# A change to a kernel

A Trainium2 kernel in raw Bass. Each change is traced through the code before it is run; then its result is given, and at the end why.

## The inputs

From the reference program:

~~~python
D_MODEL = 1024
BATCH = 1
SEQ = 1024
DEPTH = 1
CHUNK = 64
QUERY_BLOCK = 128
FOX_HEAD_DIM = 64
N_FOX_HEADS = (D_MODEL // 2) // FOX_HEAD_DIM
D_FOX = N_FOX_HEADS * FOX_HEAD_DIM
GDN_HEAD_DIM = 128
N_GDN_HEADS = (D_MODEL // 2) // GDN_HEAD_DIM
D_GDN = N_GDN_HEADS * GDN_HEAD_DIM
D_MIX = D_FOX + D_GDN
CONV_K = 4
D_FF = 4 * D_MODEL
EPS = 1e-6
PROJ_SIZES = (D_FOX, D_FOX, D_FOX, N_FOX_HEADS, D_GDN, D_GDN, D_GDN, N_GDN_HEADS, N_GDN_HEADS, D_GDN)
D_PROJ = sum(PROJ_SIZES)
kernel_name = "fox_gdn_hymba_sandwich_block"
_drawn_inputs = setup_inputs
def setup_inputs(seed: int = 0) -> dict:
    key = jax.random.key(seed)
    ks = jax.random.split(key, 16)
    f32 = jnp.float32
    def gain(k, n):
        return 1.0 + 0.1 * jax.random.normal(k, (n,), f32)
    x = jax.random.normal(ks[0], (BATCH, SEQ, D_MODEL), f32)
    pre_mix_norm = gain(ks[1], D_MODEL)
    w_in = jax.random.normal(ks[2], (D_MODEL, D_PROJ), f32) * D_MODEL ** -0.5
    fox_f_bias = 3.0 + 0.5 * jax.random.normal(ks[3], (N_FOX_HEADS,), f32)
    fox_out_norm = gain(ks[4], FOX_HEAD_DIM)
    gdn_conv_w = jax.random.normal(ks[5], (CONV_K, 3 * D_GDN), f32) * CONV_K ** -0.5
    gdn_a_log = jnp.log(jax.random.uniform(ks[6], (N_GDN_HEADS,), f32, 1.0, 16.0))
    dt = jnp.exp(jax.random.uniform(ks[7], (N_GDN_HEADS,), f32, np.log(1e-3), np.log(1e-1)))
    gdn_dt_bias = dt + jnp.log(-jnp.expm1(-dt))
    gdn_out_norm = gain(ks[8], GDN_HEAD_DIM)
    w_out = jax.random.normal(ks[9], (D_MIX, D_MODEL), f32) * D_MIX ** -0.5
    post_mix_norm = gain(ks[10], D_MODEL)
    pre_mlp_norm = gain(ks[11], D_MODEL)
    w_up = jax.random.normal(ks[12], (D_MODEL, D_FF), f32) * D_MODEL ** -0.5
    w_down = jax.random.normal(ks[13], (D_FF, D_MODEL), f32) * D_FF ** -0.5
    post_mlp_norm = gain(ks[14], D_MODEL)
    return {"x": x, "pre_mix_norm": pre_mix_norm, "w_in": w_in, "fox_f_bias": fox_f_bias,
            "fox_out_norm": fox_out_norm, "gdn_conv_w": gdn_conv_w, "gdn_a_log": gdn_a_log,
            "gdn_dt_bias": gdn_dt_bias, "gdn_out_norm": gdn_out_norm, "w_out": w_out,
            "post_mix_norm": post_mix_norm, "pre_mlp_norm": pre_mlp_norm, "w_up": w_up,
            "w_down": w_down, "post_mlp_norm": post_mlp_norm}
def setup_inputs(seed=0):
    import zlib
    import numpy as np
    out = dict(_drawn_inputs(seed))
    spreads = {}
    factors = {}
    for name, (base, spread) in spreads.items():
        noise = np.random.default_rng([zlib.crc32(name.encode()), seed]).standard_normal(out[name].shape)
        drawn = base * np.exp(spread * noise) if base else spread * noise
        out[name] = __import__('jax').numpy.asarray(drawn.astype(out[name].dtype))
    for name, factor in factors.items():
        out[name] = (out[name] * factor).astype(out[name].dtype)
    return out
~~~

## The kernel

This version passes the check below. Parts that the changes do not touch are left out, as marked.

~~~python
from contextlib import ExitStack
import itertools
import concourse.bass as bass
from concourse import mybir
F32 = mybir.dt.float32
F32R = mybir.dt.float32r
BF16 = mybir.dt.bfloat16
ALU = mybir.AluOpType
ACT = mybir.ActivationFunctionType
AX_X = mybir.AxisListType.X
P = 128
SEQ = 1024
D = 1024
KT = D // P
NT = SEQ // P
HALF = SEQ // 2
# ... lines 17 to 40 left out
PAIR_KINDS = [("FV", 0), ("GZ", 0), ("GQ", 0), ("FQ", 0), ("GK", 0), ("FK", 0), ("GV", 0),
# ... lines 42 to 50 left out
HT = NT // 2
# ... lines 52 to 66 left out
FOX_CHUNKS = [(i, c) for i, (_, _, qb) in enumerate(FOX_TILES) for c in range(qb // 4 + 1)]
# ... lines 68 to 124 left out
def list_fox():
    for i, (_, _, qb) in enumerate(FOX_TILES):
# ... lines 127 to 214 left out
def sp_times(item, start, wire):
# ... lines 216 to 221 left out
    held, busy = {"fox": (3.2, 4.9), "g": (0.5, 2.2)}.get(item[1], (0.5, 1.12))
    wire = max(start + 2.3, wire) + busy
    return start + held, wire + 0.2, wire
def times_of(engine, item):
    if engine == "sp":
        held, lands, _ = sp_times(item, 0.0, 0.0)
# ... lines 228 to 241 left out
def fill_follows(p, what, g, lev):
    before = [reader((p, w, g, l)) for w, l in {
        "X": [("TX", lev - 1)] * (lev > BASE), "TX": [("X", lev), ("XR", lev - 1)],
        "XR": [] if lev < BASE else [("TX", lev)] if lev < LEVELS - 1 else [("X", lev), ("XR", lev - 1)],
        "W": [("XR", LEVELS - 1), ("k", 0)], "U": [("XR", LEVELS - 1), ("v", 0)]}.get(what, [])]
    if what in ("fv", "z", "k", "q", "v"):
        before.append(("sp", "load", what, p))
    elif what in ("N", "A"):
        before += [("sp", "load", w, p) for w in ("k", "q")[:1 if what == "N" else 2]]
    elif (what, lev) in (("X", BASE), ("XR", BASE - 1)):
# ... lines 252 to 265 left out
        before = FOX_CHUNKS[max(m - 2, 0)]
        return [("act", "exp", n)] + [("pe", "turn") + FOX_CHUNKS[m - 1]] * (m >= 1) + [(copied_by(*before), "copy") + before] * (m >= 2)
    if kind == "pv":
        before = [(copied_by(n, c), "copy", n, c), reader((FOX_TILES[n][0], "fv", 1, 0))]
# ... lines 270 to 272 left out
    before = [reader((n, w, c // HT, 0)) for w in "UA"] + [("pool", "qd", n), ("pool", "kd", (n, "k", 1, 0))]
# ... lines 274 to 276 left out
def act_follows(kind, n=None, c=0):
    if kind == "square":
        p, what, g, _ = n
# ... lines 280 to 284 left out
        before = norms_before("gdn", p - 2, 1) if what == "z" else last_state(p - 2) if what == "W" else []
# ... lines 286 to 301 left out
        before = divmod(NCHUNK * n + c - 1, NCHUNK)
# ... lines 303 to 312 left out
def dve_follows(kind, n, c=0):
    if kind in ("mean", "scale", "kb"):
        p, what, g, _ = n
# ... lines 316 to 324 left out
        before = [fill(*n)]
        if what == "v":
            before += [("pool", "power", (p, "k", g, 0))] + [fill(p - 1, "U", g, 0)] * (p >= 1)
        elif what in ("N", "A"):
# ... lines 329 to 341 left out
        before = FOX_TILES[n - 2][2] // 4
# ... lines 343 to 370 left out
def sp_follows(kind, what, n=0):
# ... lines 372 to 382 left out
    return [fill(n - 1, what, 1, 0)] + [fill(n - 1, w, 1, 0) for w in {"k": "NA", "q": "A"}.get(what, "")] + [("pool", "qd", n - 1)] * (what == "q")
# ... lines 384 to 390 left out
    after, way = {key: [] for key in before}, {}
# ... lines 392 to 424 left out
def plan():
    order = {engine: [item for item, _ in BEGUN[engine]] for engine in ENGINES}
    done = {(engine,) + item: t for engine in ENGINES for item, t in BEGUN[engine]}
    keys = [(engine,) + item for engine in ENGINES for item in ITEMS[engine] if (engine,) + item not in done]
    before = {key: follows(key) for key in keys}
# ... lines 430 to 447 left out
    while open_keys:
        read = {bank: FREE_FROM["act"] * (bank > 3) if key is None else done[bank_reader(key)] for bank, key in holder.items() if key is None or bank_reader(key) in done}
        bank = min(read, key=read.get) if read else None
# ... lines 451 to 490 left out
TAIL = numbered(TAILS)
MEAN = numbered([item[1] for item in ORDER["dve"] if item[0] == "tail_mean"])
NORM_SUM = numbered_of("dve", "mean")
K_SCALE = numbered_of("dve", "scale")
FOX_RR = numbered([tail for tail in MEAN if tail[0] == "fox"])
NORMS = [item[1:] for item in ORDER["dve"] if item[0] == "tail_norm"]
NORM = numbered(NORMS)
# ... lines 498 to 503 stand in the diff
    return (6, 7, 5, 4, 3) if f < IN_PRE else (1, 6, 7, 5, 2, 4, 3)
IN_SPLIT_ORDER, IN_UP_ORDER = list(IN_BEFORE), list(IN_BEFORE)
for _f in range(NPAIR):
    IN_SPLIT_ORDER += [(_f, i) for i in in_turns(_f)]
    IN_UP_ORDER += [(_f, i) for i in ((1, 6, 5, 7, 2, 4, 3) if _f == NPAIR - 1 else in_turns(_f))]
IN_UP, IN_SPLIT = numbered(IN_UP_ORDER), numbered(IN_SPLIT_ORDER)
def in_ring_of(f, i):
    if (f, i) in IN_BEFORE:
        return ("A", "X", "B", "A")[IN_BEFORE.index((f, i))]
    return {1: "A", 2: "B"}.get(i, i)
IN_RING_BEFORE, _user = {}, {}
for _n in IN_SPLIT_ORDER:
    IN_RING_BEFORE[_n] = _user.get(in_ring_of(*_n))
    _user[in_ring_of(*_n)] = _n
def in_splits_after(f, i):
    if f + 1 == NPAIR:
        return ()
    count, target = IN_SPLIT[(0, 3)], 0
    for g in range(f + 1):
        for j in in_turns(g):
            count = max(count, target)
            target = IN_SPLIT[(g + 1, j)] if (g + 1, j) not in IN_BEFORE else 0
            if (g, j) == (f, i):
                return IN_SPLIT_ORDER[count:max(count, target)]
# ... lines 528 to 540 left out
def build(nc, x, pre_mix_norm, w_in, fox_f_bias, fox_out_norm, gdn_conv_w, gdn_a_log,
# ... lines 542 to 548 left out
    with ExitStack() as ctx:
        def sem(name):
            return ctx.enter_context(nc.semaphore(name))
        ps = ctx.enter_context(nc.psum_tensor("ps", [P, 8 * 512], F32))
        def banks(first, count=1):
            return ps[:, first * 512:(first + count) * 512]
        def placed(name, at, shape, dt=F32):
            return nc.alloc_sbuf_tensor_at(name, shape, dt, offset=at)
        HK = KT // 2
# ... lines 558 to 573 left out
        x_ss = placed("x_ss", 146208, [P, NT])
# ... lines 575 to 580 left out
        x_in = [placed(f"x_in{s}", at, [P, D]) for s, at in enumerate((212928, 217024, 221120, 225216, 196544, 200640))]
        x_n = [placed(f"x_n{s}", 127232 + 4096 * s, [P, D]) for s in range(2)]
        x_sq = placed("x_sq", 135424, [P, D])
        pre_row = placed("pre_row", 139520, [P, D])
        gate_w = placed("gate_w", 163776, [P, KT, P])
        gate_w_hi = placed("gate_w_hi", 204736, [P, KT, P], F32R)
        gate_w_lo = placed("gate_w_lo", 208832, [P, KT, P], F32R)
        gate_y = placed("gate_y", 131328, [P, SEQ])
# ... lines 589 to 594 stand in the diff
        i_b22 = placed("i_b22", 94336, [P, HK, HALF])
        i_t1 = placed("i_t1", 102528, [P, HK, HALF])
        i_t3 = placed("i_t3", 110720, [P, HK, HALF])
        I_BT_AT = {6: 147392, 7: 163776, 5: 180160, 4: 196544, 3: 212928}
        i_bt_hi = {i: placed(f"i_bt_hi{i}", at, [P, HK, HALF], F32R) for i, at in I_BT_AT.items()}
        i_bt_lo = {i: placed(f"i_bt_lo{i}", at + 8192, [P, HK, HALF], F32R) for i, at in I_BT_AT.items()}
        i_bt_raw = {6: i_raw[:, 0:HK, :], 7: i_t3[:, :, :], 5: i_t1[:, :, :], 4: i_raw[:, HK:KT, :], 3: i_b22[:, :, :]}
        i_top = [placed(f"i_top{s}", 20608 + 4096 * s, [P, KT, P]) for s in range(2)]
# ... lines 603 to 669 left out
        gate_ps = banks(6, 2)
        turned_ps = banks(4)
        scan_ps, fox_s = banks(0), banks(4, 2)
        def fox_t(n):
            return banks(BANK[("pe", "turn") + FOX_CHUNKS[n]])
        def fox_o(i):
            return banks(BANK[("pe", "pv", i, 0)])
        def late_scan(h, c):
            return banks(BANK[("pe", "scan_o", h, c)])
        def bank(f):
            return banks(BANK[("pe", "fill", FILLS[f])])
# ... lines 681 to 686 left out
        def tokens(n):
            return slice(HALO + n * HALF, HALO + (n + 1) * HALF)
# ... lines 689 to 705 left out
        gate_w_loaded = sem("gate_w_loaded")
        group_loaded = [sem(f"group_loaded{s}") for s in range(18)]
        x_square = sem("x_square")
# ... lines 709 to 711 left out
        x_turned = sem("x_turned")
        x_hi = sem("x_hi")
        x_raw = sem("x_raw")
        x_lo = sem("x_lo")
# ... lines 716 to 720 left out
        gate_w_hi_ready = sem("gate_w_hi_ready")
# ... lines 722 to 760 left out
        v_new_ready = sem("v_new_ready")
        state_ready = sem("state_ready")
        o_read = sem("o_read")
        late_out = sem("late_out")
        k_hi_ready = sem("k_hi_ready")
        k_lo_ready = sem("k_lo_ready")
        q_hi_ready = sem("q_hi_ready")
        q_ready = sem("q_ready")
# ... lines 769 to 774 stand in the diff
        fox_read = sem("fox_read")
        gdn_square_done = sem("gdn_square_done")
        rr_ready = sem("rr_ready")
        norm_sum = sem("norm_sum")
        scale_step = sem("scale_step")
        tail_mean = sem("tail_mean")
        tail_power = sem("tail_power")
        z_normed = sem("z_normed")
# ... lines 783 to 793 left out
        BT_PARTS = (slice(0, 3 * P), slice(3 * P, 4 * P), slice(0, 4 * P))
        POST_ORDER = []
        for _f in range(NPAIR):
            if _f >= 1 and not pair_is_conv(_f - 1) and PAIR_KINDS[_f - 1][0] in ("GZ", "FQ"):
                POST_ORDER.append((_f - 1, 0))
            if _f >= 2 and pair_is_conv(_f - 2):
                POST_ORDER.append((_f - 2, 1))
            if _f >= 1 and not pair_is_conv(_f - 1) and PAIR_KINDS[_f - 1][0] in ("GZ", "FQ"):
                POST_ORDER.append((_f - 1, 1))
            if _f >= 1 and pair_is_conv(_f - 1):
                POST_ORDER.append((_f - 1, 0))
# ... lines 805 to 811 stand in the diff
            return 4 * f + I_S_ORDER.index(i) + 1
        def i_weights(f, i):
            top, bot = i_top[f % 2], i_bot[f % 2]
            if i == 1:
                return top[:, 0:HK, :]
            if i == 2:
                return top[:, HK:KT, :]
            if i == 4:
# ... lines 820 to 946 left out
        def mixed_banks(t):
            return banks(6, 2) if t == 1 else fox_s
        def m_high(t):
            return m_hi[t % 2] if t else m_first
        def out_banks(t):
            return banks(2 * (t % 2), 2)
# ... lines 953 to 961 left out
        UP, SPLIT = numbered(UP_ORDER), numbered(SPLIT_ORDER)
        def ring_of(f, i):
            if (f, i) in BEFORE:
                return ("A", "X", "B")[BEFORE.index((f, i)) % 3]
            return {1: "A", 2: "B"}.get(i, i)
        RING_BEFORE = {}
        ring_user = {}
        for n in SPLIT_ORDER:
            RING_BEFORE[n] = ring_user.get(ring_of(*n))
            ring_user[ring_of(*n)] = n
        def splits_after(f, i):
            if f + 1 == FP:
                return ()
            count, target = SPLIT[(0, 3)], 0
            for g in range(f + 1):
                for j in up_turns(g):
                    count = max(count, target)
                    target = SPLIT[(g + 1, j)] if (g + 1, j) not in BEFORE else 0
                    if (g, j) == (f, i):
                        return SPLIT_ORDER[count:max(count, target)]
# ... lines 982 to 989 left out
        def c_bank(f, which):
            return banks(4 * (f % 2) + "abcd".index(which))
# ... lines 992 to 1021 left out
        def d_bank(p, m):
            return banks(4 * SET_OF[p] + m)
        def wd_wait(eng, quadrant, kf):
            j = [q == quadrant and a <= kf < b for q, a, b in WD_GROUPS].index(True)
            eng.wait_ge(group_loaded[j], 32 if j < 2 * NT else 16)
# ... lines 1027 to 1044 left out
        def _(sp):
            def load_x(t):
                if t >= 6:
                    sp.wait_ge(x_normed, t - 5)
                sp.dma_start(x_in[t % 6][:, :], x[t * P:(t + 1) * P, :]).then_inc(group_loaded[t], 16)
# ... lines 1050 to 1066 left out
            sp.dma_start(gate_w[:, :, ROW_CUM:ROW_CUM + FOX_HEADS], w_in_k[:, :, FF:FF + FOX_HEADS]).then_inc(gate_w_loaded, 16)
            sp.dma_start(gate_w[:, :, ROW_BETA:ROW_BETA + GDN_HEADS], w_in_k[:, :, GB:GB + GDN_HEADS]).then_inc(gate_w_loaded, 16)
            sp.dma_start(gate_w[:, :, ROW_G:ROW_G + GDN_HEADS], w_in_k[:, :, GA:GA + GDN_HEADS]).then_inc(gate_w_loaded, 16)
# ... lines 1070 to 1098 left out
            def load_c(kind, h):
                if h >= 1:
                    for what in {"k": "kNA", "q": "qA"}.get(kind, kind):
# ... lines 1102 to 1143 left out
            def load_w_out(c):
# ... lines 1145 to 1149 left out
                sp.dma_start(w_out_raw[c % 7][:, :, :], w_out_k[:, :, c * P:(c + 1) * P]).then_inc(group_loaded[NT + c], 16)
# ... lines 1151 to 1187 left out
            def load_lanes(p):
                for g in range(2):
                    sp.wait_ge(dve_prep, DVE_PREP[("read", (p, "N", g, 0))])
                for b in range(NBLOCK):
                    rows = slice(BLOCK * b, BLOCK * (b + 1))
# ... lines 1193 to 1196 left out
            def store_lanes(p):
# ... lines 1198 to 1205 left out
                for b in range(NBLOCK):
                    rows = slice(BLOCK * b, BLOCK * (b + 1))
# ... lines 1208 to 1272 left out
            def store_act(f, i):
                tile = {4: c22[f % 2], 2: c21[f % 2], 1: c11[f % 3]}.get(i)
# ... lines 1275 to 1297 left out
            def load_wd(j):
# ... lines 1299 to 1306 left out
                sp.dma_start(wd[quadrant][:, a:b, :], w_down[(FP * r + a) * P:(FP * r + b) * P, c * HALF:(c + 1) * HALF]
                             .rearrange("(k p) n -> p k n", p=P)).then_inc(group_loaded[j], 16)
# ... lines 1309 to 1333 left out
                        sp.wait_ge(xn_stored[s], 16 * HT)
                    sp.dma_start(xn_top[:, :, :], xn_dram[0:HALF, :].rearrange("(t p) d -> p t d", p=P)).then_inc(late_loaded, 16)
                    sp.dma_start(xn_bot[:, :, :], xn_dram[HALF:SEQ, :].rearrange("(t p) d -> p t d", p=P)).then_inc(late_loaded, 16)
            for n in range(NT):
                t = final_tile(n)
                src = c_top[:, t, :] if t < HT else c_bot[:, t - HT, :]
                sp.wait_ge(final_ready, n + 1)
                sp.dma_start(out[t * P:(t + 1) * P, :], src).then_inc(stored, 16)
# ... lines 1342 to 1357 stand in the diff
                if IN_RING_BEFORE[n] is not None:
                    act.wait_ge(i_done, IN_UP[IN_RING_BEFORE[n]])
                elif r == 7:
                    act.wait_ge(x_turned, NT)
                elif r == 5:
                    act.wait_ge(x_bt_lo, I_BT[(6, 1)])
                elif r in (4, 3):
                    act.wait_ge(x_bt_lo, I_BT[(4, 2)])
                nc.scalar.activation(i_ring_hi[r][:, :, :], i_weights(f, i), ACT.Copy).then_inc(i_hi_ready, 1)
            def bt_hi_part(i, part):
# ... lines 1368 to 1373 left out
                elif i == 7:
                    act.wait_ge(x_lo, HT + tiles)
                else:
                    act.wait_ge(x_raw, HT + tiles)
# ... lines 1378 to 1381 left out
                nc.scalar.activation(i_bt_hi[i][:, :, cols], i_bt_raw[i][:, :, cols], ACT.Copy).then_inc(x_bt_hi, 1)
            def p1_out(f):
                after(act, f, 1)
                if f >= 3:
                    act.wait_ge(i_step, in_c(f - 3, "u2"))
                elif f == 2:
                    act.wait_ge(gate_dve, 4)
                    act.wait_ge(gate_act, 5)
                nc.scalar.activation(i_p1[f % 3][:, :], i_bank(f, "a"), ACT.Copy).then_inc(i_p1_copied, 1)
# ... lines 1391 to 1398 left out
            def c11_out(f):
                after(act, f, 2)
                side_free(f)
                nc.scalar.activation(o_top[f % 2][:, tokens(0)], i_bank(f, "a"), ACT.Copy).then_inc(i_c11_copied, 1)
            def tap0(f, s):
# ... lines 1404 to 1415 left out
                nc.scalar.activation(conv_y[s][:, :], side(f, s)[:, 0:SEQ], ACT.Copy, scale=conv_tap(f, s, 0)).then_inc(tap0_done, 1)
            def post(f, s):
                kind, _ = PAIR_KINDS[f]
                if pair_is_conv(f):
                    act.wait_ge(conv_step, conv_count(f, len(CONV_OPS) // 2 * (s + 1)))
                    nc.scalar.activation(conv_y[s][:, :], conv_y[s][:, :], ACT.Silu).then_inc(post_done, 1)
                    return
                act.wait_ge(i_step, in_c(f, "c12"))
                act.wait_ge(i_c11_copied, f + 1)
                tile = side(f, s)[:, HALO:HALO + SEQ]
                if kind == "GZ":
# ... lines 1427 to 1455 stand in the diff
                for i in (6, 7):
                    bt_hi_part(i, part)
            i_hi(0, 6)
            i_hi(0, 7)
            c11_out(0)
            c11_out(1)
            bt_hi_part(4, 2)
            i_hi(0, 5)
# ... lines 1464 to 1469 left out
            i_hi(0, 4)
            i_hi(0, 3)
# ... lines 1472 to 1487 left out
            def k_hi(n):
# ... lines 1489 to 1493 left out
                nc.scalar.activation(k_parts(n)[:, :], kk_raw[:, :], ACT.Copy).then_inc(k_hi_ready, 1)
# ... lines 1495 to 1506 left out
            def square(name):
                p, what, g, _ = name
# ... lines 1509 to 1511 left out
                if what == "k":
                    if p >= 1:
                        act.wait_ge(pool_prep, POOL_PREP[("kd", (p - 1, "k", g, 0))])
                    nc.scalar.activation(kn[:, g, :, :], bank4(FILL[name] - 1), ACT.Square).then_inc(act_prep, 1)
# ... lines 1516 to 1518 left out
                nc.scalar.activation(q_sq[:, :, :], bank4(FILL[name] - 1), ACT.Square).then_inc(act_prep, 1)
            def read(name):
                p, what, g, _ = name
                s, four = p % 2, slice(4 * g, 4 * g + 4)
                if what == "mask":
                    act.wait_ge(filled, FILL[name])
                    for i, tile in enumerate(level_masks()):
                        done = nc.scalar.activation(tile, bank4(FILL[name] - 1)[:, i, :], ACT.Copy)
                    done.then_inc(act_prep, 1)
                    return
                dst = {"fv": v_tok[s][:, four, :], "z": z_tok[s][:, four, :],
                       "XR": r_inv[:, g, :, :], "W": w_all[s][:, four, :]}.get(what)
# ... lines 1531 to 1535 left out
                if what == "X":
                    half = bank(FILL[name] - 1)[HB:, 0:4 * HB].rearrange("p (t d) -> p t d", t=4)
                    nc.scalar.activation(xb[HB:, g, :, 0:HB], half, ACT.Copy).then_inc(act_prep, 1)
# ... lines 1539 to 1541 left out
                nc.scalar.activation(dst, bank4(FILL[name] - 1), ACT.Copy).then_inc(act_prep, 1)
            def p_chunk(i, c):
# ... lines 1544 to 1548 left out
                nc.scalar.activation(probs_t[n % 2][:, 0:nb, :], fox_t(n)[:, 0:nb * P].rearrange("p (t d) -> p t d", t=nb), ACT.Copy).then_inc(pt_copied[n % 2], 1)
            def queries(i):
# ... lines 1551 to 1557 left out
                nc.scalar.activation(q_hi[i % 2][:, :], q2[n % 2][:, qb * P:(qb + 1) * P], ACT.Copy).then_inc(q_hi_ready, 1)
            def fox_exps(i):
# ... lines 1560 to 1564 left out
                nc.scalar.activation(probs[i % 2][:, 0:nk], probs[i % 2][:, 0:nk], ACT.Exp, bias=row_min[:, i % 2:i % 2 + 1], scale=-1.0,
                                     accum_out=row_sum[:, n % 2, qb:qb + 1]).then_inc(fox_exp, 1)
            def fox_out(i):
# ... lines 1568 to 1574 left out
                nc.scalar.activation(mixed_fox(qb // HT, h)[:, qb % HT, hh * FOX_DIM:(hh + 1) * FOX_DIM], fox_o(i)[:, 0:FOX_DIM], ACT.Copy)
                if i >= 1:
                    act.wait_ge(fox_read, i)
                nc.scalar.activation(sq_fox[:, :], fox_o(i)[:, 0:FOX_DIM], ACT.Square, accum_out=fox_ss[:, hh, qb:qb + 1]).then_inc(fox_read, 1)
            def o_out(h, c):
# ... lines 1580 to 1586 left out
                nc.scalar.activation(mixed_gdn(c // HT, h)[:, c % HT, :], src, ACT.Copy).then_inc(o_read, 1)
            def gdn_square(h, c):
# ... lines 1589 to 1594 left out
                nc.scalar.activation(sq_gdn[:, :], mixed_gdn(c // HT, h)[:, c % HT, :], ACT.Square,
                                     accum_out=gdn_ss[:, c:c + 1]).then_inc(gdn_square_done, 1)
            def w_hi_part(c):
                act.wait_ge(group_loaded[NT + c], 16)
# ... lines 1599 to 1601 left out
                nc.scalar.activation(big_hi[:, :, c * P:(c + 1) * P], w_out_raw[c % 7][:, :, :], ACT.Copy).then_inc(w_out_hi, 1)
            def m_hi_part(t):
# ... lines 1604 to 1608 left out
                nc.scalar.activation(m_high(t)[:, :, :], mixed_banks(t).rearrange("p (k m) -> p k m", k=KT), ACT.Copy).then_inc(m_hi_ready, 1)
            heads = iter(ORDER["act"])
            def take(count):
                for item in itertools.islice(heads, count):
# ... lines 1613 to 1639 left out
            for f in range(NPAIR):
                for n, i in enumerate(in_turns(f)):
                    if i == 1:
                        p1_out(f)
                    elif i == 2:
                        c11_out(f)
                    for g, j in in_splits_after(f, i):
                        i_hi(g, j)
# ... lines 1648 to 1655 left out
                    if f == NPAIR - 1:
                        take({1: 1, 3: 4, 6: 1}.get(n, 0))
# ... lines 1658 to 1670 left out
            def out_square(t):
# ... lines 1672 to 1674 left out
                nc.scalar.activation(y_buf[t % 2][:, :], out_banks(t), ACT.Square, accum_out=o_ss[:, t:t + 1]).then_inc(o_square, 1)
            def x_new_square(t):
                act.wait_ge(x_new_ready, t + 1)
                nc.scalar.activation(y_buf[t % 2][:, :], x_t[t % 2][:, :], ACT.Square, accum_out=o_ss[:, NT + t:NT + t + 1]).then_inc(o_square, 1)
            def h2_out(t):
                act.wait_ge(h2_turned, t + 1)
                if t < HT:
                    cols = slice(t * P, (t + 1) * P)
                    turned = banks(6, 2).rearrange("p (k m) -> p k m", k=KT)
                    nc.scalar.activation(ba_hi[:, :, cols], turned, ACT.Copy).then_inc(h2_hi_ready, 1)
                    nc.scalar.activation(h_raw[:, :, cols], turned, ACT.Copy).then_inc(h2_raw_ready, 1)
                else:
                    cols = slice((t - HT) * P, (t - HT + 1) * P)
                    nc.scalar.activation(h_b22[:, :, cols], banks(7).rearrange("p (k m) -> p k m", k=HK), ACT.Copy).then_inc(h2_raw_ready, 1)
            def up_hi(f, i):
# ... lines 1690 to 1707 left out
                nc.scalar.activation(ring_hi[r][:, :, :], up_weights(f, i), ACT.Copy).then_inc(u_hi_ready, 1)
            def bt_hi_part(i, part):
                begin, tiles = BT_PIECES[(i, part)]
                cols = slice(begin * P, tiles * P)
# ... lines 1712 to 1725 left out
                nc.scalar.activation(bt_hi[i][:, :, cols], bt_raw[i][:, :, cols], ACT.Copy).then_inc(bt_hi_ready, 1)
            def first_bank(f):
                return banks((0, 4, 5)[f]) if f < NPRE else c_bank(f, "a")
            def p1_out(f):
                act.wait_ge(up_done, UP[(f, 1)])
                if f >= 3:
                    act.wait_ge(c_step, c_count(f - 3, "u2"))
                elif f == 2:
                    act.wait_ge(xn_stored[0], 16 * HT)
                    act.wait_ge(h2_normed, NT - 1)
                nc.scalar.activation(p1_buf[f % 3][:, :], first_bank(f), ACT.Copy).then_inc(p1_copied, 1)
            def c11_out(f):
# ... lines 1738 to 1747 left out
                nc.scalar.activation(c11[f % 3][:, :], c11[f % 3][:, :], ACT.Square).then_inc(c11_ready, 1)
# ... lines 1749 to 1760 left out
            p1_out(0)
            up_hi(2, 1)
            x_new_square(NT - 1)
            p1_out(1)
# ... lines 1765 to 1768 left out
            p1_out(2)
# ... lines 1770 to 1782 left out
            for f in range(FP):
                for i in up_turns(f):
                    if i == 1:
                        p1_out(f)
# ... lines 1787 to 1790 left out
            def d_hi(n):
# ... lines 1792 to 1805 left out
                nc.scalar.activation(da_hi[s][:, :], a_raw[n % 4][:, :], ACT.Copy).then_inc(d_hi_ready, 1)
                wait_moving(act, n)
                nc.scalar.activation(db_hi[s][:, :], d_moving(n), ACT.Copy).then_inc(d_hi_ready, 1)
            def p1_twice(m):
# ... lines 1810 to 1815 left out
                nc.scalar.activation(banks(4 + m), banks(m), ACT.Copy).then_inc(evac_act, 1)
            def c11_block(m):
                act.wait_ge(d_done, 2 * FP)
                nc.scalar.activation(c_top[:, m, 0:HALF], banks(m), ACT.Copy).then_inc(evac_act, 1)
            def u_block(m):
# ... lines 1821 to 1823 left out
                nc.scalar.activation(c_bot[:, m, HALF:D], banks(4 + m), ACT.Copy).then_inc(evac_act, 1)
            def v_block(m):
                act.wait_ge(d_done, 4 * FP)
                nc.scalar.activation(c_bot[:, m, 0:HALF], banks(m), ACT.Copy).then_inc(evac_act, 1)
            def u_back(m):
                act.wait_ge(evac_act, E_V + m + 1)
                nc.scalar.activation(banks(m), c_bot[:, m, HALF:D], ACT.Copy).then_inc(evac_act, 1)
            def bottom_square(m):
# ... lines 1832 to 1834 left out
                nc.scalar.activation(sq_buf[:, :], c_bot[:, m, :], ACT.Square, accum_out=o_ss[:, 2 * NT + m:2 * NT + m + 1]).then_inc(o_square, 1)
            def top_left_square(m):
# ... lines 1837 to 1839 left out
                nc.scalar.activation(sq_buf[:, 0:HALF], c_top[:, m, 0:HALF], ACT.Square, accum_out=top_ss[:, m:m + 1]).then_inc(top_sum, 1)
            def top_right_square(m):
# ... lines 1842 to 1846 left out
                nc.scalar.activation(sq_buf[:, 0:HALF], banks(4 + m), ACT.Square, accum_out=o_ss[:, n:n + 1]).then_inc(o_square, 1)
# ... lines 1848 to 1864 left out
                elif p == 6 and 9 <= k < 9 + HT:
                    top_left_square(k - 9)
            for m in range(HT):
                top_right_square(m)
        @block.vector
        def _(dve):
            def x_out(t):
                turned = x_banks(t).rearrange("p (k m) -> p k m", k=KT)
# ... lines 1873 to 1883 stand in the diff
            def i_lo(f, i):
                r = in_ring_of(f, i)
                dve.wait_ge(i_hi_ready, IN_SPLIT[(f, i)])
                nc.vector.tensor_tensor(i_ring_lo[r][:, :, :], i_weights(f, i), i_ring_hi[r][:, :, :].bitcast(F32), ALU.subtract).then_inc(i_lo_ready, 1)
            def bt_lo_part(i, part):
                cols = BT_PARTS[part]
                dve.wait_ge(x_bt_hi, I_BT[(i, part)])
# ... lines 1891 to 1901 stand in the diff
                    dve.wait_ge(x_turned, t - 1)
# ... lines 1903 to 1914 stand in the diff
            nc.vector.tensor_tensor(gate_w_lo[:, :, :], gate_w[:, :, :], gate_w_hi[:, :, :].bitcast(F32), ALU.subtract).then_inc(gate_w_lo_ready, 1)
            bt_lo_part(5, 0)
            bt_lo_part(3, 0)
            x_out(NT - 1)
            bt_lo_part(5, 1)
            bt_lo_part(3, 1)
            for part in range(2):
                for i in (6, 7):
                    bt_lo_part(i, part)
            i_lo(0, 6)
            i_lo(0, 7)
# ... lines 1926 to 1930 left out
            i_lo(0, 5)
            bt_lo_part(4, 2)
            log_rows = slice(ROW_CUM, ROW_BETA + GDN_HEADS)
            g_rows = slice(ROW_G, ROW_G + GDN_HEADS)
            r_rows = slice(ROW_REST, ROW_REST + GDN_HEADS)
# ... lines 1936 to 1957 left out
            def gates_out(half):
                dve.wait_ge(gate_turned, 2 + half)
                cols = slice(half * HT, (half + 1) * HT)
# ... lines 1961 to 1996 left out
            def k_lo(n):
                dve.wait_ge(k_hi_ready, n + 1)
                lower = slice(FOX_DIM, 2 * FOX_DIM)
                nc.vector.tensor_tensor(k_parts(n)[lower, :], kk_raw[lower, :], k_parts(n)[lower, :].bitcast(F32), ALU.subtract).then_inc(k_lo_ready, 1)
            def norm_mean(name):
                p, what, g, _ = name
# ... lines 2003 to 2013 left out
            def norm_scale(name):
                p, _, g, _ = name
                four = slice(4 * g, 4 * g + 4)
# ... lines 2017 to 2024 left out
            def k_grown(name):
                p, _, g, _ = name
# ... lines 2027 to 2079 left out
            def read(name):
                p, what, g, lev = name
                s, four = p % 2, slice(4 * g, 4 * g + 4)
# ... lines 2083 to 2117 left out
            def fox_scores(i):
# ... lines 2119 to 2124 left out
                nc.vector.tensor_tensor_reduce(out=probs[i % 2][:, 0:nk], in0=fox_s[:, 0:nk], in1=cum_row[n % 2][:, 0:nk], scale=-1.0,
                                               scalar=-LOWEST, op0=ALU.add, op1=ALU.min,
                                               accum_out=row_min[:, i % 2:i % 2 + 1]).then_inc(fox_max, 1)
# ... lines 2128 to 2140 left out
            def mean(tail):
                what, n, half = tail
                cols = slice(half * HT, (half + 1) * HT)
# ... lines 2144 to 2173 left out
            def take(count):
                for item in itertools.islice(heads, count):
# ... lines 2176 to 2205 left out
            i_lo(0, 4)
            c_out(0, 7)
            i_lo(0, 3)
            for f in range(NPAIR):
                for n, i in enumerate(in_turns(f)):
                    if i > 2 and (f, i) not in ((0, 6), (0, 7)):
                        c_out(f, i)
                    for g, j in in_splits_after(f, i):
                        i_lo(g, j)
# ... lines 2215 to 2223 left out
                    if f == NPAIR - 1:
                        take({2: 1, 4: 1, 5: 1}.get(n, 0))
# ... lines 2226 to 2231 left out
            def h2_lo_part(t):
                dve.wait_ge(h2_raw_ready, t + 1)
                cols = slice(t * P, (t + 1) * P)
                nc.vector.tensor_tensor(ba_lo[:, :, cols], banks(6, 2).rearrange("p (k m) -> p k m", k=KT), ba_hi[:, :, cols].bitcast(F32),
                                        ALU.subtract).then_inc(h2_lo_ready, 1)
            def t1_part(t):
                cols = slice((t - HT) * P, (t - HT + 1) * P)
                dve.wait_ge(h2_turned, t + 1)
                nc.vector.tensor_tensor(h_t1[:, :, cols], banks(6).rearrange("p (k m) -> p k m", k=HK), h_raw[:, 0:HK, cols],
                                        ALU.subtract).then_inc(t1_ready, 1)
            def t3_part(t):
                cols = slice((t - HT) * P, (t - HT + 1) * P)
                dve.wait_ge(h2_raw_ready, t + 1)
                nc.vector.tensor_tensor(h_t3[:, :, cols], h_b22[:, :, cols], banks(6).rearrange("p (k m) -> p k m", k=HK),
# ... lines 2246 to 2268 left out
            def bt_lo_part(i, part):
                begin, end = BT_PIECES[(i, part)]
                cols = slice(begin * P, end * P)
# ... lines 2272 to 2286 left out
            def t2_part(t):
                cols = slice((t - HT) * P, (t - HT + 1) * P)
# ... lines 2289 to 2292 left out
            def t4_part(t):
                cols = slice((t - HT) * P, (t - HT + 1) * P)
# ... lines 2295 to 2372 left out
            def c22_block(m):
                dve.wait_ge(d_done, 5 * FP)
                dve.wait_ge(evac_act, E_BACK + m + 1)
                nc.vector.tensor_tensor(c_bot[:, m, HALF:D], banks(4 + m), c_bot[:, m, 0:HALF], ALU.add).then_inc(evac_dve, 1)
            def c21_block(m):
                dve.wait_ge(d_done, 6 * FP)
                nc.vector.tensor_tensor(c_bot[:, m, 0:HALF], banks(m), c_bot[:, m, 0:HALF], ALU.add).then_inc(evac_dve, 1)
# ... lines 2380 to 2401 left out
            def top_finish(m):
# ... lines 2403 to 2405 left out
                nc.vector.scalar_tensor_tensor(out=right, in0=banks(4 + m), scalar=o_rs[:, n:n + 1], in1=post_mlp_row[:, HALF:D],
# ... lines 2407 to 2432 left out
        def _(pool):
            nc.gpsimd.memset(minus_half[:, :], -0.5).then_inc(cleared, 1)
            nc.gpsimd.memset(zeros[:, :], 0.0).then_inc(cleared, 1)
            nc.gpsimd.memset(gate_w[:, :, :], 0.0).then_inc(cleared, 1)
# ... lines 2437 to 2443 left out
            def x_t24_part(t):
                cols = slice((t - HT) * P, (t - HT + 1) * P)
                pool.wait_ge(x_t1, t - HT + 1)
                pool.wait_ge(x_raw, t + 1)
                nc.gpsimd.tensor_tensor(i_raw[:, 0:HK, cols], i_b22[:, :, cols], i_t1[:, :, cols], ALU.subtract).then_inc(x_t24, 1)
                pool.wait_ge(x_t24, 2 * (t - HT) + 1)
                nc.gpsimd.tensor_tensor(i_raw[:, HK:KT, cols], i_raw[:, HK:KT, cols], i_raw[:, 0:HK, cols], ALU.subtract).then_inc(x_t24, 1)
# ... lines 2451 to 2473 left out
            pool.wait_ge(x_square, NT)
# ... lines 2475 to 2498 left out
            def k_decayed(name):
                p, _, g, _ = name
                four = slice(4 * g, 4 * g + 4)
# ... lines 2502 to 2523 left out
            def power(tail):
                what, n, half = tail
                cols = slice(half * HT, (half + 1) * HT)
# ... lines 2527 to 2570 left out
            def t24_part(t):
                cols = slice((t - HT) * P, (t - HT + 1) * P)
# ... lines 2573 to 2648 left out
                    t_part(i, kf)
            for kf in range(FP):
                t_part(4, kf)
            for kf in range(FP):
                t_part(5, kf)
            for n in range(NT):
                power(2 * NT + n)
        @block.tensor
# ... lines 2657 to 2664 stand in the diff
            def in_up(f, i):
                r = in_ring_of(f, i)
                acc = i_bank(f, {1: "a", 2: "a", 6: "b", 7: "c", 4: "c", 5: "d", 3: "d"}[i])
                if i == 1:
                    b_hi, b_lo = i_ba_hi[:, 0:HK, :], i_ba_lo[:, 0:HK, :]
                elif i == 2:
                    b_hi, b_lo = i_ba_hi[:, HK:KT, :], i_ba_lo[:, HK:KT, :]
                else:
                    b_hi, b_lo = i_bt_hi[i][:, :, :], i_bt_lo[i][:, :, :]
                pe.wait_ge(i_lo_ready, IN_SPLIT[(f, i)])
                if i == 2:
                    pe.wait_ge(i_p1_copied, f + 1)
                elif i == 4:
                    if f == 0:
                        pe.wait_ge(x_bt_lo, I_BT[(4, 2)])
                    pe.wait_ge(i_step, in_c(f, "u3"))
                elif i == 3:
# ... lines 2682 to 2687 stand in the diff
                    pe.wait_ge(gate_read, 2)
                elif f >= 2 and i == 1:
                    pe.wait_ge(i_c11_copied, f - 1)
                    if f == 3:
                        pe.wait_ge(gates_copied, 4)
                        pe.wait_ge(gates_exp, 4)
                elif f >= 2:
                    pe.wait_ge(i_step, in_c(f - 2, {6: "u2", 7: "c21", 5: "c12"}[i]))
                first = i in (1, 6, 7, 5)
                for k in range(HK):
                    nc.tensor.matmul(acc, i_ring_hi[r][:, k, :], b_hi[:, k, :], start=(first and k == 0), stop=False, skip_group_check=True)
                    nc.tensor.matmul(acc, i_ring_hi[r][:, k, :], b_lo[:, k, :], start=False, stop=False, skip_group_check=True)
                    last = nc.tensor.matmul(acc, i_ring_lo[r][:, k, :], b_hi[:, k, :], start=False, stop=(k == HK - 1), skip_group_check=True)
                last.then_inc(i_done, 1)
            def gate_products(half, terms):
                acc = gate_ps[:, half * HALF:(half + 1) * HALF]
                for n, (first_k, b_hi, b_lo) in enumerate(terms):
                    if half == 1 and n >= 1:
                        pe.wait_ge(x_bt_lo, I_BT[(5 if n == 1 else 3, 1)])
                    for k in range(HK):
                        w_hi, w_lo = gate_w_hi[:, first_k + k, :], gate_w_lo[:, first_k + k, :]
# ... lines 2709 to 2712 left out
            def turn_gates(half):
                if half == 0:
                    pe.wait_ge(gate_dve, 5)
                    pe.wait_ge(gate_act, 5)
                    pe.wait_ge(conv_ready, 1)
                else:
                    pe.wait_ge(gates_copied, 2)
                    pe.wait_ge(gates_exp, 2)
                for t in range(HT):
# ... lines 2722 to 2737 stand in the diff
            gate_products(0, left)
            gate_products(1, [left[0], (0, i_bt_hi[5][:, :, :], i_bt_lo[5][:, :, :]), (HK, i_bt_hi[3][:, :, :], i_bt_lo[3][:, :, :])])
            def four_products(f, lhs, rhs):
                for i in range(4):
                    last = nc.tensor.matmul(bank(f)[:, i * P:(i + 1) * P], lhs(i), rhs(i), start=True, stop=True)
                last.then_inc(filled, 1)
            def four_halves(f, rows, lhs, rhs):
                for i in range(4):
# ... lines 2746 to 2767 left out
            def keep_clock(acc, count):
                for _ in range(count):
                    nc.tensor.matmul(acc[:, 0:P], ident_bf[:, :], causal_bf[:, :], start=True, stop=True)
            def prep(name):
# ... lines 2772 to 2779 left out
                tok = [slice((4 * g + i) * P, (4 * g + i + 1) * P) for i in range(4)]
# ... lines 2781 to 2803 left out
                elif what == "X":
# ... lines 2805 to 2812 left out
                    else:
                        four_halves(f, slice(HB, P), lambda i: n_low[0:HB, g, i, HB:], lambda i: t_inv[0:HB, g, i, 0:HB])
# ... lines 2815 to 2824 left out
                elif what == "XR":
                    after_act("X", g, lev)
                    after_act("XR", g, lev - 1)
                    four_halves(f, slice(0, HB), lambda i: xb[HB:, g, i, 0:HB], lambda i: r_inv[HB:, g, i, HB:])
# ... lines 2829 to 2918 left out
            def take(count):
                for item in itertools.islice(heads, count):
# ... lines 2921 to 2933 left out
                    elif kind == "keep":
                        pe.wait_ge(masks_ready, 2)
                        bank_is_free(("pe",) + item)
                        keep_clock(banks(BANK[("pe",) + item]), item[2])
                    else:
                        scan_second(n, item[2])
            for f, i in IN_UP_ORDER[len(IN_BEFORE):]:
# ... lines 2941 to 2948 left out
                in_up(f, i)
                if f == NPAIR - 1:
                    take({7: 3, 2: 1, 4: 1}.get(i, 0))
            take(None)
            def turn_h2(t):
# ... lines 2954 to 2956 left out
                for k in range(KT):
                    last = nc.tensor.transpose(banks(6, 2)[:, k * P:(k + 1) * P], y_buf[t % 2][:, k * P:(k + 1) * P], ident)
# ... lines 2959 to 2962 left out
            keep_clock(banks(3), 24)
            for t in range(NT):
# ... lines 2965 to 2969 left out
                for n in range(2):
# ... lines 2971 to 2974 left out
                    acc = banks(2 * (t % 2) + n)
                    cols = slice(n * HALF, (n + 1) * HALF)
# ... lines 2977 to 2983 left out
            def up(f, i):
# ... lines 2985 to 2987 left out
                acc = banks((0, 4, 5)[f]) if (f, i) in BEFORE else c_bank(f, acc)
# ... lines 2989 to 3032 left out
            def d_product(n, m, start, stop):
                s, acc = d_slot(n), d_bank(n // FP, m)
                cols = slice(m * P, (m + 1) * P)
# ... lines 3036 to 3108 left out
~~~

## The check

Each version is built for the chip and then run in the instruction-level simulator with its race detector on. The run must end, and the outputs must be finite and agree with the reference within bounds. A version can fail by a data race, a semaphore race, a deadlock, NaN or inf, wrong values, a read of memory that it has not written, or a refusal by the build. The simulator fills memory that was never written with NaN and refuses most reads of bytes that still belong to an earlier tile. The race detector takes semaphore waits and drains, with what follows from them, as order. Queue order serves between TensorE's matmuls and transposes, except in the row-tile case below; on another engine it does not order a compute instruction's write after an earlier compute instruction's read, whatever the distance. It also counts as data races, when nothing orders them, two engines on one PSUM bank and 32-partition quadrant, reads included; two matmuls from different row tiles of one tiling mode into one bank and quadrant; and two Pool instructions in which different Q7 cores both read or both write the same 16 partitions, the cores being counted from each operand's start partition. A wait on an engine's compute instruction covers its earlier compute instructions. Most reads of SBUF or PSUM bytes last written under another tensor's name are refused, padding included.

## Change 1, to the kernel above

~~~diff
--- before.py
+++ after.py
@@ -498,6 +498,7 @@
 LATE_OUT = numbered([key[2:] for key in BANK if key[1] == "scan_o"])
 def norms_of(t):
     return max(count for (_, (_, tile)), count in NORM.items() if tile == t)
+WARM = (80, 16, 16, 12)
 IN_PRE = 2
 IN_BEFORE = [(0, 1), (1, 1), (0, 2), (1, 2)]
 def in_turns(f):
@@ -589,6 +590,8 @@
         gate_u = placed("gate_u", 110848, [P, SEQ])
         gate_rows = gate_u
         keep = placed("keep", 114944, [P, SEQ])
+        warm_f32 = placed("warm_f32", 212928, [P, P // 2])
+        warm = placed("warm", 212928, [P, P], BF16)
         i_ba_hi = placed("i_ba_hi", 45184, [P, KT, HALF], F32R)
         i_ba_lo = placed("i_ba_lo", 61568, [P, KT, HALF], F32R)
         i_raw = placed("i_raw", 77952, [P, KT, HALF])
@@ -769,6 +772,7 @@
         fox_scored = sem("fox_scored")
         fox_max = sem("fox_max")
         fox_exp = sem("fox_exp")
+        warm_ready = sem("warm_ready")
         fox_turned = sem("fox_turned")
         pt_copied = [sem(f"pt_copied{s}") for s in range(2)]
         fox_pv = sem("fox_pv")
@@ -805,7 +809,9 @@
         POST_ORDER.append((NPAIR - 2, 1))
         POST = numbered(POST_ORDER)
         def x_banks(t):
-            return banks(6 if t % 2 == 0 else 2, 2)
+            return banks({2: 0, 3: 4}.get(t, 6 if t % 2 == 0 else 2), 2)
+        def x_banks_before(t):
+            return t - 4 if t < 6 else t - 2
         def i_bank(f, which):
             return banks(4 * (f % 2) + "abcd".index(which))
         def i_s_count(f, i):
@@ -1342,16 +1348,21 @@
             sp.wait_ge(stored, 32 + 16 * NT)
         @block.scalar
         def _(act):
-            def x_out(t):
+            def x_square_of(t):
+                act.wait_ge(group_loaded[t], 16)
+                if t >= 1:
+                    act.wait_ge(x_square, t)
+                nc.scalar.activation(x_sq[:, :], x_in[t % 6][:, :], ACT.Square, accum_out=x_ss[:, t:t + 1]).then_inc(x_square, 1)
+            def x_high(t):
+                act.wait_ge(x_turned, t + 1)
+                nc.scalar.activation(i_ba_hi[:, :, t * P:(t + 1) * P], x_banks(t).rearrange("p (k m) -> p k m", k=KT), ACT.Copy).then_inc(x_hi, 1)
+            def x_copy(t):
                 act.wait_ge(x_turned, t + 1)
                 turned = x_banks(t).rearrange("p (k m) -> p k m", k=KT)
                 if t < HT:
-                    cols = slice(t * P, (t + 1) * P)
-                    nc.scalar.activation(i_ba_hi[:, :, cols], turned, ACT.Copy).then_inc(x_hi, 1)
-                    nc.scalar.activation(i_raw[:, :, cols], turned, ACT.Copy).then_inc(x_raw, 1)
+                    nc.scalar.activation(i_raw[:, :, t * P:(t + 1) * P], turned, ACT.Copy).then_inc(x_raw, 1)
                 else:
-                    cols = slice((t - HT) * P, (t - HT + 1) * P)
-                    nc.scalar.activation(i_b22[:, :, cols], turned[:, HK:KT, :], ACT.Copy).then_inc(x_raw, 1)
+                    nc.scalar.activation(i_b22[:, :, (t - HT) * P:(t - HT + 1) * P], turned[:, HK:KT, :], ACT.Copy).then_inc(x_raw, 1)
             def i_hi(f, i):
                 n, r = (f, i), in_ring_of(f, i)
                 wait_i_weights(act, f, i)
@@ -1427,29 +1438,36 @@
                     nc.scalar.activation(tile, tile, ACT.Silu).then_inc(post_done, 1)
                 else:
                     nc.scalar.activation(tile, tile, ACT.Copy, scale=FOX_DIM ** -0.5).then_inc(post_done, 1)
-            for t in range(NT):
-                act.wait_ge(group_loaded[t], 16)
-                if t >= 1:
-                    act.wait_ge(x_square, t)
-                nc.scalar.activation(x_sq[:, :], x_in[t % 6][:, :], ACT.Square, accum_out=x_ss[:, t:t + 1]).then_inc(x_square, 1)
-                if t == 3:
-                    i_hi(0, 1)
-                if t == 4:
-                    i_hi(1, 1)
-                if t == 5:
-                    act.wait_ge(gate_w_loaded, 48)
-                    nc.scalar.activation(gate_w_hi[:, :, :], gate_w[:, :, :], ACT.Copy).then_inc(gate_w_hi_ready, 1)
-                if t >= 2:
-                    x_out(t - 2)
-                if t == 6:
-                    i_hi(0, 2)
-                    p1_out(0)
-            x_out(NT - 2)
+            x_square_of(0)
+            x_square_of(1)
+            x_square_of(2)
+            x_high(0)
+            x_square_of(3)
+            x_high(1)
+            x_copy(0)
+            i_hi(0, 1)
+            x_high(2)
+            x_copy(1)
+            x_high(3)
+            x_copy(2)
+            x_square_of(4)
+            x_copy(3)
+            i_hi(1, 1)
+            x_square_of(5)
+            p1_out(0)
+            i_hi(0, 2)
+            x_copy(4)
+            x_square_of(6)
+            act.wait_ge(gate_w_loaded, 48)
+            nc.scalar.activation(gate_w_hi[:, :, :], gate_w[:, :, :], ACT.Copy).then_inc(gate_w_hi_ready, 1)
+            x_square_of(7)
+            x_copy(5)
             i_hi(1, 2)
             p1_out(1)
+            x_copy(6)
             bt_hi_part(5, 0)
             bt_hi_part(3, 0)
-            x_out(NT - 1)
+            x_copy(NT - 1)
             bt_hi_part(5, 1)
             bt_hi_part(3, 1)
             for part in range(2):
@@ -1873,11 +1891,11 @@
                 if t < HT:
                     cols = slice(t * P, (t + 1) * P)
                     dve.wait_ge(x_hi, t + 1)
-                    dve.wait_ge(x_raw, t + 1)
                     nc.vector.tensor_tensor(i_ba_lo[:, :, cols], turned, i_ba_hi[:, :, cols].bitcast(F32), ALU.subtract).then_inc(x_lo, 1)
                 else:
                     cols = slice((t - HT) * P, (t - HT + 1) * P)
                     dve.wait_ge(x_turned, t + 1)
+                    dve.wait_ge(x_raw, t - HT + 1)
                     nc.vector.tensor_tensor(i_t1[:, :, cols], turned[:, 0:HK, :], i_raw[:, 0:HK, cols], ALU.subtract).then_inc(x_t1, 1)
                     dve.wait_ge(x_raw, t + 1)
                     nc.vector.tensor_tensor(i_t3[:, :, cols], i_b22[:, :, cols], turned[:, 0:HK, :], ALU.subtract).then_inc(x_lo, 1)
@@ -1891,11 +1909,10 @@
                 if i == 4:
                     dve.wait_ge(gate_done, 2)
                 nc.vector.tensor_tensor(i_bt_lo[i][:, :, cols], i_bt_raw[i][:, :, cols], i_bt_hi[i][:, :, cols].bitcast(F32), ALU.subtract).then_inc(x_bt_lo, 1)
-            for t in range(NT):
+            def x_mean_of(t):
                 dve.wait_ge(x_square, t + 1)
                 nc.vector.tensor_scalar(x_ms[:, t:t + 1], x_ss[:, t:t + 1], 1.0 / D, EPS, ALU.mult, ALU.add).then_inc(x_mean, 1)
-                if t >= 2:
-                    x_out(t - 2)
+            def x_norm(t):
                 if t == 0:
                     dve.wait_ge(pre_row_loaded, 16)
                 if t >= 2:
@@ -1903,12 +1920,32 @@
                 dve.wait_ge(x_power, t + 1)
                 nc.vector.scalar_tensor_tensor(out=x_n[t % 2][:, :], in0=x_in[t % 6][:, :], scalar=x_rs[:, t:t + 1], in1=pre_row[:, :],
                                                op0=ALU.mult, op1=ALU.mult).then_inc(x_normed, 1)
-                if t == 4:
-                    i_lo(0, 1)
-                if t == 5:
-                    i_lo(1, 1)
-                if t == 6:
-                    i_lo(0, 2)
+            nc.vector.memset(warm_f32[:, :], 0.0).then_inc(warm_ready, 1)
+            x_mean_of(0)
+            x_norm(0)
+            x_mean_of(1)
+            x_norm(1)
+            x_mean_of(2)
+            x_norm(2)
+            x_mean_of(3)
+            x_out(0)
+            x_norm(3)
+            x_out(1)
+            i_lo(0, 1)
+            x_out(2)
+            x_out(3)
+            x_mean_of(4)
+            x_norm(4)
+            i_lo(1, 1)
+            x_mean_of(5)
+            x_norm(5)
+            x_out(4)
+            i_lo(0, 2)
+            x_mean_of(6)
+            x_norm(6)
+            x_mean_of(7)
+            x_out(5)
+            x_norm(7)
             x_out(NT - 2)
             i_lo(1, 2)
             dve.wait_ge(gate_w_hi_ready, 1)
@@ -2657,8 +2694,9 @@
         def _(pe):
             def turn_x(t):
                 pe.wait_ge(x_normed, t + 1)
-                if t >= 2:
-                    pe.wait_ge(x_lo, t - 1)
+                if t >= HT:
+                    pe.wait_ge(x_lo, x_banks_before(t) + 1)
+                    pe.wait_ge(x_raw, x_banks_before(t) + 1)
                 for k in range(KT):
                     last = nc.tensor.transpose(x_banks(t)[:, k * P:(k + 1) * P], x_n[t % 2][:, k * P:(k + 1) * P], ident)
                 last.then_inc(x_turned, 1)
@@ -2682,6 +2720,9 @@
                     pe.wait_ge(i_step, in_c(f, "c22"))
                 elif (f, i) == (0, 1):
                     pe.wait_ge(x_lo, HT)
+                    pe.wait_ge(x_raw, HT - 1)
+                elif (f, i) == (1, 1):
+                    pe.wait_ge(x_raw, HT)
                 elif f == 0 and i in (6, 7):
                     pe.wait_ge(x_bt_lo, I_BT[(i, 1)])
                 elif f == 1 and i in (7, 5):
@@ -2722,16 +2763,24 @@
                     cols = slice((half * HT + t) * P, (half * HT + t + 1) * P)
                     last = nc.tensor.transpose(turned_ps[:, t * P:(t + 1) * P], gate_rows[:, cols], ident)
                 last.then_inc(gate_turned, 1)
+            def warm_up(count):
+                for _ in range(count):
+                    nc.tensor.matmul(x_banks(3)[:, 0:P], warm[:, :], warm[:, :], start=True, stop=True)
+            pe.wait_ge(warm_ready, 1)
+            warm_up(WARM[0])
             pe.wait_ge(ident_loaded, 16)
-            for t in range(5):
+            for t in range(HT):
                 turn_x(t)
+                if t < HT - 1:
+                    warm_up(WARM[t + 1])
             in_up(0, 1)
+            turn_x(4)
+            in_up(1, 1)
             turn_x(5)
-            in_up(1, 1)
+            in_up(0, 2)
             turn_x(6)
-            in_up(0, 2)
+            in_up(1, 2)
             turn_x(7)
-            in_up(1, 2)
             pe.wait_ge(gate_w_lo_ready, 1)
             pe.wait_ge(x_lo, NT - 1)
             left = [(0, i_ba_hi[:, 0:HK, :], i_ba_lo[:, 0:HK, :]), (HK, i_ba_hi[:, HK:KT, :], i_ba_lo[:, HK:KT, :])]
~~~

### Trace

1. The diff, in order.
- `WARM = (80, 16, 16, 12)`: matmul counts.
- `warm_f32` [P, 64] F32 and `warm` [P, 128] BF16, both at SBUF offset 212928.
- New semaphore `warm_ready`.
- `x_banks`: t=2 takes banks 0-1 and t=3 takes banks 4-5; `x_banks_before` is added.
- Activation queue: `x_out` is split into `x_high` and `x_copy`, the loop's squares become `x_square_of`, and the loop is unrolled in a new order.
- Vector queue: the wait on `x_raw` leaves the t<HT branch, a wait `x_raw, t - HT + 1` joins the other branch, a memset of `warm_f32` is added, and the loop is unrolled.
- TensorE: `turn_x` waits on both `x_lo` and `x_raw` from t=4, `in_up(0,1)` and `in_up(1,1)` get `x_raw` waits, `warm_up` is added, and the turns are reordered.

2. `x_banks`. Banks by t: 0→6,7; 1→2,3; 2→0,1; 3→4,5; 4→6,7; 5→2,3; 6→6,7; 7→2,3. `x_banks_before` gives 4→0, 5→1, 6→4, 7→5, which are the prior users of the same banks. `turn_x(4)` waits `x_lo` ≥ 1 and `x_raw` ≥ 1; `turn_x(7)` waits for 6 of each. `x_lo` counts one per tile on the Vector queue and `x_raw` one per tile on the Activation queue. The read by `x_high(0)` precedes the `x_lo` of tile 0, which waits on `x_hi` ≥ 1. These bank reuses are ordered.

3. Could `in_up(0,1)`, in bank 0, write while tile 2 is still being read? It waits `x_lo` ≥ 4 and `x_raw` ≥ 3. Tile 2's copy is the third `x_raw` and its low part the third `x_lo`, so both reads have ended. `in_up(1,1)`, in bank 4, waits `x_raw` ≥ 4, with `x_lo` ≥ 4 already passed on that queue. Tile 3 is done there.

4. Can the Vector and Activation engines read one bank together now that `x_raw` is no longer waited for in the t<HT branch? The low part of tile t waits only for `x_hi` ≥ t+1. `x_copy(0)` on the Activation queue reads banks 6-7 after `x_turned` ≥ 1, with no wait on `x_lo`. `x_out(0)` on the Vector queue reads the same banks after `x_hi` ≥ 1. Before the change, the Vector read waited for `x_raw` ≥ t+1, after both Activation reads. Now `x_copy(0)` follows `x_high(1)` while `x_out(0)` follows `x_mean_of(3)`, and neither waits for the other. The Trainium skill (PSUM page) says that two engines on one bank and quadrant collide, reads against reads included. The same holds for `x_copy(1)`, `x_copy(2)` and `x_copy(3)` against `x_out(1)`, `x_out(2)` and `x_out(3)`. This is a bank race.

5. The upper tiles. `x_out(4)` waits `x_turned` ≥ 5 and `x_raw` ≥ 1 and reads `turned[:, 0:HK, :]`, which is bank 6. `x_copy(4)` reads `turned[:, HK:KT, :]`, which is bank 7. HK = 4 tiles of 128 make 512 columns, one bank, so these two reads stay apart. The `i_raw` columns of tile t−4 are covered by `x_raw` ≥ t−3.

6. The warm buffer's address. `x_in` takes 212928 for s=0, with 4096 bytes per partition, so it covers 212928 to 217023. `warm_f32` is 64·4 = 256 bytes and `warm` is 128·2 = 256 bytes, both 212928 to 213183. They sit on the head of `x_in0`. Does anything hold the load back? `load_x(0)` waits only `if t >= 6`, and `warm_ready` is waited for in the tensor block alone among the new lines. The calls of `load_x` lie in left-out, unchanged lines, which cannot wait for a semaphore made by this diff. The load of `x_in0` is therefore unordered with the memset and with the reads of `warm` in the first `warm_up` call. The last three `warm_up` calls come after `turn_x(0)`, `turn_x(1)` and `turn_x(2)`, by which time those bytes hold x written as `x_in0`. A memset landing after the load would also zero 64 columns of tile 0.

7. Who writes `warm` under that name before its first read? The only write is `nc.vector.memset(warm_f32[:, :], 0.0)`, under the name `warm_f32`. The read is `nc.tensor.matmul(x_banks(3)[:, 0:P], warm[:, :], warm[:, :], ...)`, under `warm`, a separate `placed` tensor and not a `.bitcast` of the first. The check refuses most reads of bytes last written under another tensor's name. The first tensor instruction after `pe.wait_ge(warm_ready, 1)` does exactly that. If the load landed after the memset and before the read, the last writer is `x_in0`, which is another name too. No schedule gives `warm` a writer of its own.

8. Operands of the matmul: BF16 on both sides, F32 in PSUM, 128 columns within bank 4, each with `start=True`. The output region is rewritten by `turn_x(3)`, on the same engine and later in its order. Legality adds no fault here.

9. Can the tensor queue stall? `turn_x(2)` waits `x_normed` ≥ 3. `x_norm(2)` is issued on the Vector queue before `x_out(0)`, and its printed needs are `x_square` and `x_power`. On the Activation queue `x_square_of(2)` comes before `x_high(0)`. `turn_x(3)` needs `x_norm(3)`, which follows `x_out(0)`; that needs `x_hi` ≥ 1, from `x_high(0)` after `turn_x(0)`. `x_copy(4)` follows `i_hi(0, 2)`, and `turn_x(4)` needs `x_norm(4)`, issued after `x_out(3)`. `p1_out(0)` needs `in_up(0, 1)`, which needs `x_raw` ≥ 3, and `x_copy(2)` is ahead of it. No cycle shows in the printed lines.

10. Ranking. Three faults stand: the name mismatch on `warm`, the unordered load over the same bytes, and the Vector and Activation reads of one bank in tiles 0 to 3. The bank race needs turned tiles, so it comes later. The load over the memset is unordered from the start, while the first warm matmul follows one short memset. The read of `warm` is met first and is refused whatever the schedule. The forecast is a refused read of another tensor's bytes, with a data race as the close rival should the detector judge the load earlier.

Verdict before the run: it reads memory that it has not written, or goes out of bounds (chance of passing: 3 in 100).

### Result

The version read memory that it had not written, or went out of bounds.

~~~text
RuntimeError: Attempt to read data for sbuf tensor warm_87 (id: 44) accessed memory that's potentially conflicting with
  - warm_f32_86 (line 557, 
~~~

## Trying a fix

Step 7 found the refusal: `warm_87` is the bytes' reader, `warm_f32_86` the conflicting writer. One tensor must do both. Step 6's load needs other bytes: `i_t1`'s head is rewritten after `x_turned` 5. Step 4's shared banks need each `x_copy` below HT behind `x_lo`.

~~~diff
--- before.py
+++ after.py
@@ -591,6 +591,5 @@
         gate_rows = gate_u
         keep = placed("keep", 114944, [P, SEQ])
-        warm_f32 = placed("warm_f32", 212928, [P, P // 2])
-        warm = placed("warm", 212928, [P, P], BF16)
+        warm = placed("warm", 102528, [P, P], BF16)
         i_ba_hi = placed("i_ba_hi", 45184, [P, KT, HALF], F32R)
         i_ba_lo = placed("i_ba_lo", 61568, [P, KT, HALF], F32R)
@@ -1361,4 +1360,5 @@
                 turned = x_banks(t).rearrange("p (k m) -> p k m", k=KT)
                 if t < HT:
+                    act.wait_ge(x_lo, t + 1)
                     nc.scalar.activation(i_raw[:, :, t * P:(t + 1) * P], turned, ACT.Copy).then_inc(x_raw, 1)
                 else:
@@ -1921,5 +1921,5 @@
                 nc.vector.scalar_tensor_tensor(out=x_n[t % 2][:, :], in0=x_in[t % 6][:, :], scalar=x_rs[:, t:t + 1], in1=pre_row[:, :],
                                                op0=ALU.mult, op1=ALU.mult).then_inc(x_normed, 1)
-            nc.vector.memset(warm_f32[:, :], 0.0).then_inc(warm_ready, 1)
+            nc.vector.memset(warm[:, :], 0.0).then_inc(warm_ready, 1)
             x_mean_of(0)
             x_norm(0)
~~~

`warm` is now written and read under one name. `x_out(4)` rewrites its bytes only after `x_turned` 5, behind every warm matmul. The new `x_lo` wait orders both engines' bank reads; `x_high(t)` and the squares needed stand before each `x_copy(t)`, so no cycle shows. The main risks are a left-out tile at 102528 and a left-out wait that leaned on the old queue order; both look less likely than a pass. Chance of passing: 77 in 100.

The patched version passed the check.

The run bears out the cure: `warm` has its own writer, at bytes the `x_in0` load does not touch. The wait on `x_lo` ends the unordered reads of a tile's banks by Activation and Vector, and it also holds back what follows each `x_copy` below HT in the Activation queue; restoring Vector's `x_raw` wait was another place. The forecast's two worries about left-out lines did not come true. No run tested a hunk alone, and the patched version was not run on a chip.

## Why change 1 failed

The rule that decides comes from the check: most reads of bytes last written under another tensor's name are refused, the matmul's read of `warm` among them. A semaphore orders the two accesses but does not make the names agree. Before the change there was no warm tile; the printed tensors at 212928 were `x_in0` and `i_bt_hi3`.

Steps 4 and 6 are faults of their own, which the message does not report. Vector's wait on `x_raw` kept the banks apart before.

On a chip. Only the checker objects to this; by the code and the pages no harm to the result on a chip follows (not run).

The trace in hindsight. Step 9 is false in one detail: it gives the printed needs of `x_norm(2)` as `x_square` and `x_power`, but the kernel also prints `dve.wait_ge(x_turned, t - 1)` for tiles from 2 on, so `x_norm(2)` waits for `turn_x(0)` too. That adds no cycle, since `turn_x(0)` needs only `x_normed` ≥ 1 and the waits before it. Step 7 holds and decided the verdict. Step 6 says too flatly that the bytes hold x after the turns: if the memset lands after the load, as its own last sentence allows, they hold zeros written as `warm_f32`. Step 6 rests partly on left-out calls of `load_x`, reasonably, since unchanged lines cannot wait on `warm_ready`. The first result settles only which fault the check reports first. The pass of the patched version does not settle whether the check would have reported the bank race of step 4 or the load overlap of step 6, since the patch mends all three together.

To carry over. When a change lays two named tensors on one SBUF address, check that each read uses the name under which its bytes were last written; a semaphore between the write and the read does not satisfy this check. Also list which other tensor already occupies that address and what orders its writers.
